# A change to a kernel

A Trainium2 kernel in Tile for eight cores. Each change is traced through the code before it is run; then its result is given, and at the end why.

## The inputs

From the reference program:

~~~python
D_MODEL = 1024
BATCH = 1
SEQ = 512
DEPTH = 2
N_MIXERS = 2
DN_HEADS = 8
DN_HEAD_DIM = 128
DN_INNER = DN_HEADS * DN_HEAD_DIM
DN_CONV = 4
DN_CHUNK = 64
DN_IN_COLS = 4 * DN_INNER + 2 * DN_HEADS
CV_WIDTH = 31
MEM_LEN = 256
XA_HEADS = 4
XA_HEAD_DIM = D_MODEL // XA_HEADS
D_FF = 4 * D_MODEL
N_DN_LAYERS = (DEPTH + 1) // 2
N_CV_LAYERS = DEPTH // 2
RMS_EPS = 1e-6
LN_EPS = 1e-5
kernel_name = "hybrid_deltanet_conformer_xattn_trunk"
~~~

The reference program's inputs, by name, type and shape, before any split over the cores:

~~~text
x: bfloat16 [1, 512, 1024]
mem: bfloat16 [1, 256, 1024]
dn_norm: bfloat16 [1, 1024]
dn_w_in: bfloat16 [1, 1024, 4112]
dn_w_conv: bfloat16 [1, 4, 3072]
dn_a_log: bfloat16 [1, 8]
dn_dt_bias: bfloat16 [1, 8]
dn_out_norm: bfloat16 [1, 128]
dn_w_out: bfloat16 [1, 1024, 1024]
cv_norm: bfloat16 [1, 1024]
cv_w_pw1: bfloat16 [1, 1024, 2048]
cv_b_pw1: bfloat16 [1, 2048]
cv_w_dw: bfloat16 [1, 31, 1024]
cv_b_dw: bfloat16 [1, 1024]
cv_ln_g: bfloat16 [1, 1024]
cv_ln_b: bfloat16 [1, 1024]
cv_w_pw2: bfloat16 [1, 1024, 1024]
cv_b_pw2: bfloat16 [1, 1024]
xa_norm: bfloat16 [2, 1024]
xa_mem_norm: bfloat16 [2, 1024]
xa_w_q: bfloat16 [2, 1024, 1024]
xa_w_kv: bfloat16 [2, 1024, 2048]
xa_w_o: bfloat16 [2, 1024, 1024]
mlp_norm: bfloat16 [2, 1024]
mlp_w_up: bfloat16 [2, 1024, 4096]
mlp_w_down: bfloat16 [2, 4096, 1024]
final_norm: bfloat16 [1024]
~~~

## The kernel

This version passes the check below. Parts that the changes do not touch are left out, as marked.

~~~python
from concourse import bass, mybir
F16 = mybir.dt.float16
BF = mybir.dt.bfloat16
F32 = mybir.dt.float32
AF = mybir.ActivationFunctionType
OP = mybir.AluOpType
AX = mybir.AxisListType
GROUPS = [list(range(8))]
C8 = ("core_a", "core_b", "hbm")
P = 128
def input_shard_spec():
    return {
        "dn_a_log": (None, C8),
        "dn_dt_bias": (None, C8),
        "dn_w_out": (None, None, C8),
        "cv_norm": (None, C8),
        "cv_w_dw": (None, None, C8),
        "cv_b_dw": (None, C8),
        "cv_ln_g": (None, C8),
        "cv_ln_b": (None, C8),
        "cv_w_pw2": (None, None, C8),
        "cv_b_pw2": (None, C8),
# ... lines 23 to 28 left out
def kernel(tc, ins, outs):
    nc = tc.nc
    out = outs[0]
    V, G, T = nc.vector, nc.gpsimd, nc.tensor
    class Act:
        def __init__(self):
            self.load, self.seen = None, []
        def _dep(self, a, b):
            tc.add_manual_dep(a.ins, b.ins.name, mybir.DependencyInfo(mybir.DependencyClass.NoSync, mybir.DependencyReason.DATA), reason="table order")
        def preload(self, name):
            i = nc.scalar.preload_act_table_set(name)
            for s in self.seen:
                self._dep(i, s)
            self.load, self.seen = i, []
        def activation(self, *a, **k):
            i = nc.scalar.activation(*a, **k)
            if a[2] in (AF.Ln, AF.Exp, AF.Silu, AF.Tanh):
                self._dep(i, self.load)
                self.seen.append(i)
            return i
        def copy(self, *a, **k):
            return nc.scalar.copy(*a, **k)
    A = Act()
    A.preload("natural_log_exp_and_others")
    pid = nc.partition_id()
    head = pid // 2
    MM = 0.131
    XCH = 3.0
    import contextlib
    es = contextlib.ExitStack()
    with es:
        W = es.enter_context(tc.sbuf_pool(name="W", bufs=1))
        R = es.enter_context(tc.sbuf_pool(name="R", bufs=2))
        R1 = es.enter_context(tc.sbuf_pool(name="R1", bufs=1))
        X = es.enter_context(tc.sbuf_pool(name="X", bufs=1))
        TF = es.enter_context(tc.sbuf_pool(name="TF", bufs=12))
        TH = es.enter_context(tc.sbuf_pool(name="TH", bufs=4))
        PP = es.enter_context(tc.psum_pool(name="PP", bufs=8))
        EN = mybir.EngineType
        es.enter_context(tc.manual_schedule(engines={EN.SP}))
        KB = 1024
        def ps(shape=(P, 512), dt=F32):
            return PP.tile(list(shape), dt, name="ps")
        def tf():
            return TF.tile([P, 256], F32, name="tf")
        def th(dt):
            return TH.tile([P, 256], dt, name="th")
        def hxt(h):
            return R.tile([P, 2080], F16, name=f"hx{h}")
        def rx8(t):
            return t[:, 0:2048].rearrange("p (r f) -> p r f", r=8)
        def bc(ap, n):
            return ap.unsqueeze(1).broadcast_to([ap.shape[0], n, ap.shape[1]])
        def kp(ap):
            return ap.rearrange("(k p) f -> p k f", p=P)
        def w(shape, dt, name):
            return W.tile(shape, dt, name=name)
        d = w
        def sl(t):
            return slice(t * P, (t + 1) * P)
        HS = [slice(0, 256), slice(256, 512)]
        dma = nc.sync.dma_start
        xr = X.tile([P, 4, 1024], BF, name="xr", offset=0)
        xh = X.tile([P, 8, 512], F16, name="xh", offset=8 * KB)
        win = X.tile([P, 4, 8, P], BF, name="win", offset=16 * KB)
        memr = X.tile([P, 2, 1024], BF, name="memr", offset=24 * KB)
# ... lines 95 to 100 left out
        def row(which, name, ap, n):
            c = cnt[which]
            rp[name] = (which, c)
            dma(out=(rows, rows2)[which][c:c + n, :], in_=ap)
            cnt[which] += n
        def r128(ap):
            return ap.rearrange("l (k p) -> (l k) p", p=P)
        wba = w([P, 8, 2], BF, "wba")
        sc2 = w([P, 2], BF, "sc2")
        w_in = ins["dn_w_in"][0]
        def load_x(t):
            dma(out=xr[:, t, :], in_=ins["x"][0, t * P:(t + 1) * P, :])
        def load_in(j):
            dma(out=win[:, j], in_=kp(w_in[:, bass.ds(pid * P + 1024 * j, P)]))
# ... lines 115 to 144 left out
        def load_xa(l):
            wkv[l] = w([P, 2, 8, 256], BF, "wkv")
            for j in range(2):
                dma(out=wkv[l][:, j], in_=kp(ins["xa_w_kv"][l][:, bass.ds(head * 256 + 1024 * j, 256)]))
                if j == 0:
                    wq[l] = w([P, 8, 256], BF, "wq")
                    dma(out=wq[l][:], in_=kp(ins["xa_w_q"][l][:, bass.ds(head * 256, 256)]))
        def load_o(l, **at):
            wo[l] = (X if at else W).tile([P, 8, P], BF, name=f"wo{l}", **at)
            dma(out=wo[l][:], in_=kp(ins["xa_w_o"][l]))
        def load_mlp(l, *at):
            wup[l] = X.tile([P, 8, 512], BF, name=f"wup{l}", offset=at[0]) if at else w([P, 8, 512], BF, f"wup{l}")
            dma(out=wup[l][:], in_=kp(ins["mlp_w_up"][l]))
            wdn[l] = X.tile([P, 4, 1024], BF, name=f"wdn{l}", offset=at[1]) if at else w([P, 4, 1024], BF, f"wdn{l}")
            dma(out=wdn[l][:], in_=kp(ins["mlp_w_down"][l]))
# ... lines 160 to 168 left out
        def blockdiag(tile, b):
            G.memset(tile[:], 1.0)
            n = P // b
            t3 = tile[:].rearrange("p (n b) -> p n b", b=b)
            G.affine_select(out=t3, in_=t3, pattern=[[-b, n], [0, b]], compare_op=OP.is_ge, fill=0.0, base=0, channel_multiplier=1)
            G.affine_select(out=t3, in_=t3, pattern=[[b, n], [0, b]], compare_op=OP.is_ge, fill=0.0, base=b - 1, channel_multiplier=-1)
        idb = w([P, P], BF, "idb")
        G.memset(idb[:], 1.0)
        G.affine_select(out=idb[:], in_=idb[:], pattern=[[-1, P]], compare_op=OP.is_equal, fill=0.0, base=0, channel_multiplier=1)
        id16 = w([P, P], F16, "id16")
        V.tensor_copy(out=id16[:], in_=idb[:])
        idf = w([P, P], F32, "idf")
        V.tensor_copy(out=idf[:], in_=idb[:])
# ... lines 182 to 192 left out
        e6, e5, ln16, qsc = (cst[:, i:i + 1] for i in range(4))
        triu = d([P, P], F32, "triu")
        G.memset(triu[:], 1.0)
        G.affine_select(out=triu[:], in_=triu[:], pattern=[[1, P]], compare_op=OP.is_ge, fill=0.0, base=0, channel_multiplier=-1)
        madd = d([P, P], F32, "madd")
        G.memset(madd[:], 0.0)
        G.affine_select(out=madd[:], in_=madd[:], pattern=[[1, P]], compare_op=OP.is_ge, fill=-1e30, base=0, channel_multiplier=-1)
# ... lines 200 to 213 left out
        pre = [d([P, 516], F16, f"pre{j}") for j in range(3)]
# ... lines 215 to 219 left out
        def params(rw_):
            pt = ps((P, P), BF)
            T.transpose(pt[:, :], rw_[:, :], idb[:])
            prm = w([P, P], F32, f"prm{len(prms)}")
            V.tensor_copy(out=prm[:], in_=pt[:])
            prms.append(prm)
        def col(name, i=0, n=1):
            which, c = rp[name]
            return prms[which][:, c + i:c + i + n]
        scf = w([P, 2], F32, "scf")
        nal = d([P, 1], F32, "nal")
        hres = w([P, 512], F32, "hres")
        cdiag = d([P, 12, P], BF, "cdiag")
        ddiag = w([P, 31, P], BF, "ddiag")
        dn = [{}, {}]
        def t2(h, dt, name):
            dn[h][name] = d([P, 256], dt, f"{name}{h}")
            return dn[h][name]
        def v2(ap):
            return ap[:].rearrange("p (t f) -> p t f", f=P)
        def xpart(h):
            ssx = d([P, 2], F32, f"ssx{h}")
            for i in range(2):
                t = 2 * h + i
                pk = ps((P, 1024), BF)
                for k in range(8):
                    T.transpose(pk[:, sl(k)], xr[:, t, sl(k)], idb[:])
                if t == 0:
                    params(rows)
                jk = R1.tile([P, 8, 256], F16, name="part0")
                if t != 1:
                    A.activation(jk[:, 0:4, :], xr[:, t, :].rearrange("p (a b) -> p a b", a=4), AF.Square, accum_out=ssx[:, i:i + 1])
                else:
                    V.scalar_tensor_tensor(out=jk[:, 0:4, :], in0=xr[:, t, :].rearrange("p (a b) -> p a b", a=4), scalar=1.0, in1=xr[:, t, :].rearrange("p (a b) -> p a b", a=4), op0=OP.mult, op1=OP.mult, accum_out=ssx[:, i:i + 1])
                V.tensor_tensor(out=xh[:, 0:5, sl(t)], in0=pk[:, 0:640].rearrange("p (k f) -> p k f", f=P), in1=col("dng", 0, 5).unsqueeze(2).broadcast_to([P, 5, P]), op=OP.mult)
                for k in range(5, 8):
                    A.activation(xh[:, k, sl(t)], pk[:, sl(k)], AF.Copy, scale=col("dng", k))
                yield 0.7, 0.8
            psx = ps((P, 256))
            for i in range(2):
                T.matmul(psx[:, sl(i)], lhsT=ssx[:, i:i + 1].broadcast_to([P, P]), rhs=idf[:], start=True, stop=True)
            rx = t2(h, F32, "rx")
            A.activation(rx[:], psx[:], AF.Ln, bias=e6, scale=1.0 / 1024)
            A.activation(rx[:], rx[:], AF.Exp, scale=-0.5)
            rxc = d([P, 2], F32, f"rxc{h}")
            A.activation(rxc[:], ssx[:], AF.Ln, bias=e6, scale=1.0 / 1024)
            A.activation(rxc[:], rxc[:], AF.Exp, scale=-0.5)
            dn[h]["rxc"] = rxc
            yield 0.5, 0.5, f"x{h}"
        def proj_in(h, j):
            pj = ps((P, 256))
            for k in range(8):
                T.matmul(pj[:], lhsT=win[:, j, k, :], rhs=xh[:, k, HS[h]], start=(k == 0), stop=(k == 7))
            return pj
        def conv_silu(h, j, nm, dt):
            pj = proj_in(h, j)
            if h == 0:
                for i in range(4):
                    V.tensor_scalar(out=cdiag[:, 4 * j + i, :], in0=idb[:], scalar1=col(f"conv{j}", i), scalar2=None, op0=OP.mult)
            V.tensor_tensor(out=pre[j][:, 4 + 256 * h:260 + 256 * h], in0=pj[:], in1=dn[h]["rx"][:], op=OP.mult)
            yield 8 * MM, 0.7
            pc = ps((P, 256))
            for i in range(4):
                T.matmul(pc[:], lhsT=cdiag[:, 4 * j + i, :], rhs=pre[j][:, 1 + i + 256 * h:257 + i + 256 * h], start=(i == 0), stop=(i == 3))
            yield 4 * MM, 0.2
            sg = tf()
            V.tensor_scalar(out=sg[:], in0=pc[:], scalar1=-40.0, scalar2=None, op0=OP.max)
            sigm(sg)
            o = dn[h][nm] = tf() if dt == F32 else t2(h, dt, nm)
            V.tensor_tensor(out=o[:], in0=pc[:], in1=sg[:], op=OP.mult)
            yield 0, 2.2
        def sigm(sg):
            A.activation(sg[:], sg[:], AF.Exp, scale=-1.0)
            A.activation(sg[:], sg[:], AF.Ln, bias=1.0)
            A.activation(sg[:], sg[:], AF.Exp, scale=-1.0)
        def l2(h, nm, bias, E):
            src = dn[h][nm]
            sq = th(BF)
            A.activation(sq[:], src[:], AF.Square)
            yield 0, 0.4
            p = ps((P, 256))
            T.matmul(p[:], lhsT=onesb[:], rhs=sq[:], start=True, stop=True)
            r = tf()
            A.activation(r[:], p[:], AF.Ln, bias=e6)
            if bias is None:
                A.activation(r[:], r[:], AF.Exp, scale=-0.5)
            else:
                A.activation(r[:], r[:], AF.Exp, scale=-0.5, bias=bias)
            n = t2(h, F16, nm + "n")
            E.tensor_tensor(out=n[:], in0=src[:], in1=r[:], op=OP.mult)
            yield MM, 1.3
        def gates(h):
            D_ = dn[h]
            yield f"x{h}"
            if h == 0:
                V.tensor_copy(out=scf[:], in_=sc2[:])
                A.activation(nal[:], scf[:, 1:2], AF.Exp)
            pab = ps((P, 2, 2))
            for i in range(2):
                for k in range(8):
                    T.matmul(pab[:, i, :], lhsT=xh[:, k, sl(2 * h + i)], rhs=wba[:, k, :], start=(k == 0), stop=(k == 7))
            ab = d([P, 2, 2], F32, f"ab{h}")
            V.tensor_tensor(out=ab[:], in0=pab[:], in1=D_["rxc"][:].unsqueeze(2).broadcast_to([P, 2, 2]), op=OP.mult)
            sp, sp2, g_, ncol = (d([P, 2], F32, f"{n}{h}") for n in ("sp", "sp2", "g_", "ncol"))
            beta = d([P, 2], F32, f"beta{h}")
            A.activation(sp[:], ab[:, :, 1], AF.Abs, bias=scf[:, 0:1])
            V.tensor_scalar(out=beta[:], in0=ab[:, :, 0], scalar1=-80.0, scalar2=None, op0=OP.max)
            A.activation(sp[:], sp[:], AF.Exp, scale=-1.0)
            A.activation(sp[:], sp[:], AF.Ln, bias=1.0)
            A.activation(beta[:], beta[:], AF.Exp, scale=-1.0)
            V.tensor_scalar(out=sp2[:], in0=ab[:, :, 1], scalar1=scf[:, 0:1], scalar2=0.0, op0=OP.add, op1=OP.max)
            V.tensor_tensor(out=sp[:], in0=sp[:], in1=sp2[:], op=OP.add)
            V.tensor_scalar(out=g_[:], in0=sp[:], scalar1=nal[:], scalar2=-1.0, op0=OP.mult, op1=OP.mult)
            V.tensor_scalar(out=beta[:], in0=beta[:], scalar1=1.0, scalar2=None, op0=OP.add)
            V.reciprocal(out=beta[:], in_=beta[:])
            yield 0.8, 2.0
            pgb = ps((P, 256))
            for i in range(2):
                T.matmul(pgb[:, sl(i)], lhsT=g_[:, i:i + 1].broadcast_to([P, P]), rhs=triu[:], start=True, stop=True)
            pgc = ps((P, 2))
            T.matmul(pgc[:], lhsT=triu[:], rhs=g_[:], start=True, stop=True)
            pbb = ps((P, 256))
            for i in range(2):
                T.matmul(pbb[:, sl(i)], lhsT=beta[:, i:i + 1].broadcast_to([P, P]), rhs=idf[:], start=True, stop=True)
            V.tensor_scalar(out=ncol[:], in0=pgc[:], scalar1=-1.0, scalar2=None, op0=OP.mult)
            E_ = tf()
            V.tensor_tensor(out=v2(E_), in0=v2(pgb), in1=bc(madd[:], 2), op=OP.add)
            dT = t2(h, F16, "dT")
            for i in range(2):
                A.activation(dT[:, sl(i)], E_[:, sl(i)], AF.Exp, bias=ncol[:, i:i + 1])
            dTb = t2(h, F16, "dTb")
            V.scalar_tensor_tensor(out=dTb[:], in0=pbb[:], scalar=-1.0, in1=dT[:], op0=OP.mult, op1=OP.mult)
            egc = t2(h, F32, "egc")
            A.activation(egc[:], pgb[:], AF.Exp)
            eg = d([P, 6], F32, f"eg{h}")
            A.activation(eg[:, 0:2], ncol[:], AF.Exp, scale=-1.0)
            V.tensor_tensor(out=eg[:, 2:4], in0=v2(pgb)[:, :, 127], in1=ncol[:], op=OP.add)
            A.activation(eg[:, 2:4], eg[:, 2:4], AF.Exp)
            V.scalar_tensor_tensor(out=eg[:, 4:6], in0=eg[:, 0:2], scalar=-1.0, in1=beta[:], op0=OP.mult, op1=OP.mult)
            D_["eg"], D_["beta"] = eg, beta
            yield 1.4, 1.2, f"g{h}"
        def qside(h):
            yield f"x{h}"
            yield from conv_silu(h, 0, "q", F32)
            yield from l2(h, "q", qsc, G)
            yield f"kn{h}"
            qd = t2(h, F16, "qd")
            G.tensor_tensor(out=qd[:], in0=dn[h]["qn"][:], in1=dn[h]["egc"][:], op=OP.mult)
            pai = ps((P, 256))
            for i in range(2):
                T.matmul(pai[:, sl(i)], lhsT=dn[h]["kn"][:, sl(i)], rhs=dn[h]["qn"][:, sl(i)], start=True, stop=True)
            ai = t2(h, F16, "ai")
            V.tensor_tensor(out=ai[:], in0=pai[:], in1=dn[h]["dT"][:], op=OP.mult)
            yield 0.2, 0.6, f"q{h}"
        def kside(h):
            yield f"kn{h}"
            yield f"g{h}"
            eg = dn[h]["eg"]
            pkt = ps((P, 256), F16)
            for i in range(2):
                T.transpose(pkt[:, sl(i)], dn[h]["kn"][:, sl(i)], id16[:])
            kgT, kdT = t2(h, F16, "kgT"), t2(h, F16, "kdT")
            for i in range(2):
                A.activation(kgT[:, sl(i)], pkt[:, sl(i)], AF.Copy, scale=eg[:, 4 + i:5 + i])
                V.tensor_scalar(out=kdT[:, sl(i)], in0=pkt[:, sl(i)], scalar1=eg[:, 2 + i:3 + i], scalar2=None, op0=OP.mult)
            yield 0.2, 0.8, f"kg{h}"
        def vside(h):
            yield f"x{h}"
            yield from conv_silu(h, 2, "v", F16)
            yield f"g{h}"
            pvt = ps((P, 256), F16)
            for i in range(2):
                T.transpose(pvt[:, sl(i)], dn[h]["v"][:, sl(i)], id16[:])
            vbT = t2(h, F16, "vbT")
            for i in range(2):
                V.tensor_scalar(out=vbT[:, sl(i)], in0=pvt[:, sl(i)], scalar1=dn[h]["beta"][:, i:i + 1], scalar2=None, op0=OP.mult)
            yield 0.2, 0.8, f"v{h}"
        def zside(h):
            yield f"x{h}"
            pz = proj_in(h, 3)
            zr = tf()
            V.tensor_tensor(out=zr[:], in0=pz[:], in1=dn[h]["rx"][:], op=OP.mult)
            sg = tf()
            G.tensor_scalar(out=sg[:], in0=zr[:], scalar1=-40.0, scalar2=0.0, op0=OP.max, op1=OP.add)
            sigm(sg)
            zs = t2(h, F32, "zs")
            G.tensor_tensor(out=zs[:], in0=zr[:], in1=sg[:], op=OP.mult)
            yield 8 * MM, 2.5, f"z{h}"
        state = {}
        def delta(h):
            D_ = dn[h]
            yield from xpart(h)
            yield from conv_silu(h, 1, "k", F32)
            yield from l2(h, "k", None, V)
            yield 0, 0, f"kn{h}"
            yield f"g{h}"
            kn = D_["kn"]
            pU = ps((P, 256))
            for i in range(2):
                T.matmul(pU[:, sl(i)], lhsT=kn[:, sl(i)], rhs=kn[:, sl(i)], start=True, stop=True)
            U = t2(h, F16, "U")
            V.tensor_tensor(out=U[:], in0=pU[:], in1=D_["dTb"][:], op=OP.mult)
            Fs = {}
            for b in (1, 2, 4, 8, 16, 32, 64):
                f = t2(h, F16, f"F{b}_")
                (V if b in (1, 2) else G).tensor_tensor(out=v2(f), in0=v2(U), in1=bc(lvl[b][:], 2), op=OP.mult)
                Fs[b] = f
            def pairs(nm):
                return [[d([P, P], F16, f"{nm}{j}_{2 * h + i}") for i in range(2)] for j in range(2)]
            def evac(i, out, p):
                if i == 0:
                    V.tensor_copy(out=out[:], in_=p[:])
                else:
                    A.copy(out[:], p[:])
            Z, TT, Vt = pairs("Z"), pairs("T"), pairs("V")
            for i in range(2):
                V.tensor_tensor(out=Z[0][i][:], in0=id16[:], in1=Fs[1][:, sl(i)], op=OP.add)
            yield 0.2, 1.3
            for i in range(2):
# ... lines 439 to 443 left out
            for b in (2, 4, 8, 16, 32, 64):
# ... lines 445 to 451 left out
                for i in range(2):
                    p = ps((P, P))
                    T.matmul(p[:], lhsT=Vt[cur][i][:], rhs=Z[cur][i][:], start=True, stop=True)
                    if b < 64:
                        p2 = ps((P, P))
                        T.matmul(p2[:], lhsT=Z[cur][i][:], rhs=Vt[cur][i][:], start=True, stop=True)
                        evac(i, TT[nx][i], p2)
                    evac(i, Z[nx][i], p)
                yield 0.28, 0.65
                cur = nx
            Zf = Z[cur]
            yield f"kg{h}"
            yield f"v{h}"
            wT = [d([P, P], F16, f"wT{h}{i}") for i in range(2)]
            for i in range(2):
                p = ps((P, P))
                T.matmul(p[:], lhsT=D_["kgT"][:, sl(i)], rhs=Zf[i][:], start=True, stop=True)
                A.copy(wT[i][:], p[:])
            po = ps((P, 256))
            for i in range(2):
                t = 2 * h + i
                pv = ps((P, P))
                T.matmul(pv[:], lhsT=Zf[i][:], rhs=D_["vbT"][:, sl(i)], start=True, stop=(t == 0))
                if i == 0 and t > 0:
                    yield 0.3, 0
                    yield "S1"
                if t > 0:
                    S16, Sf = state["S"]
                    T.matmul(pv[:], lhsT=wT[i][:], rhs=S16[:], start=False, stop=True)
                vn = d([P, P], F16, f"vn{t}")
                V.tensor_copy(out=vn[:], in_=pv[:])
# ... lines 483 to 487 left out
                if t < 3:
# ... lines 489 to 492 left out
                    if t == 0:
                        V.tensor_copy(out=S16n[:], in_=pS[:])
                        A.copy(Sn[:], pS[:])
                    else:
                        gl = D_["egc"][:, i * P + 127:i * P + 128]
                        V.scalar_tensor_tensor(out=S16n[:], in0=Sf[:], scalar=gl, in1=pS[:], op0=OP.mult, op1=OP.add)
                        V.scalar_tensor_tensor(out=Sn[:], in0=Sf[:], scalar=gl, in1=pS[:], op0=OP.mult, op1=OP.add)
                    state["S"] = (S16n, Sn)
                T.matmul(po[:, sl(i)], lhsT=vn[:], rhs=D_["ai"][:, sl(i)], start=(t == 0), stop=True)
                yield 0.2, 0.45, f"S{t}"
            osq = th(BF)
            A.activation(osq[:], po[:], AF.Square)
            yield f"z{h}"
            oz = tf()
            V.scalar_tensor_tensor(out=oz[:], in0=po[:], scalar=col("dno"), in1=D_["zs"][:], op0=OP.mult, op1=OP.mult)
            yield 0, 0.5
            pq = ps((P, 256))
            T.matmul(pq[:], lhsT=onesb[:], rhs=osq[:], start=True, stop=True)
            ro = tf()
            A.activation(ro[:], pq[:], AF.Ln, bias=e6, scale=1.0 / 128)
            A.activation(ro[:], ro[:], AF.Exp, scale=-0.5)
            og = R.tile([P, 256], F16, name=f"pay{h}")
            V.tensor_tensor(out=og[:], in0=oz[:], in1=ro[:], op=OP.mult)
            D_["og"] = og
        KA, VM = {}, {}
        mm = {}
        def memprep():
            ssm = d([P, 2], F32, "ssm")
            for t in range(2):
                jk = R1.tile([P, 8, 256], F16, name="part0")
# ... lines 523 to 543 left out
        def memside(l):
            if l == 0:
                yield from memprep()
            mn = w([P, 8, 256], F16, "mn")
            for k in range(8):
                G.tensor_scalar(out=mn[:, k, :], in0=mm["memT"][:, k, :], scalar1=col("memg", 8 * l + k), scalar2=1.0, op0=OP.mult, op1=OP.mult)
            wqT = X.tile([P, 2, 1024], BF, name=f"wqT{l}", offset=24 * KB)
            for j in range(2):
                p = ps((P, 1024), BF)
                for k in range(8):
                    T.transpose(p[:, sl(k)], wq[l][:, k, sl(j)], idb[:])
                for i in range(2):
                    (V.tensor_copy if i else A.copy)(wqT[:, j, i * 512:(i + 1) * 512], p[:, i * 512:(i + 1) * 512])
                yield 0.6, 0.3
            KT = w([P, 2, 256], F16, "KT")
            for j in range(2):
                p = ps((P, 256))
                for k in range(8):
                    T.matmul(p[:], lhsT=wkv[l][:, 0, k, sl(j)], rhs=mn[:, k, :], start=(k == 0), stop=(k == 7))
                V.tensor_tensor(out=KT[:, j, :], in0=p[:], in1=mm["rmb"][:], op=OP.mult)
                yield 8 * MM, 0.3
            Vm = w([P, 2, 256], F16, f"Vm{l}")
            Am = w([P, 8, 256], F16, f"Am{l}")
            KA[l], VM[l] = Am, Vm
            for m in range(2):
                p = ps((P, 256))
                for k in range(8):
                    T.matmul(p[:], lhsT=mn[:, k, sl(m)], rhs=wkv[l][:, 1, k, :], start=(k == 0), stop=(k == 7))
                A.activation(Vm[:, m, :], p[:], AF.Copy, scale=mm["rmc"][:, m:m + 1])
                yield 8 * MM, 0.3
            for k in range(8):
                p = ps((P, 256))
                for j in range(2):
                    T.matmul(p[:], lhsT=wqT[:, j, sl(k)], rhs=KT[:, j, :], start=(j == 0), stop=(j == 1))
                if k % 2:
                    V.tensor_scalar(out=Am[:, k, :], in0=p[:], scalar1=col("xag", 8 * l + k), scalar2=None, op0=OP.mult)
                else:
                    A.activation(Am[:, k, :], p[:], AF.Copy, scale=col("xag", 8 * l + k))
                yield 2 * MM, 0.3
            yield 0, 0.3, f"mem{l}"
        def memory():
            yield 0, 9.0
            params(rows2)
            hr = ps((P, 512), BF)
            for t in range(4):
                T.transpose(hr[:, sl(t)], xc[:, t, :], idb[:])
            V.tensor_copy(out=hres[:], in_=hr[:])
            yield 0.3, 0.5, "hres"
            yield from memside(0)
            for j in range(31):
                G.tensor_scalar(out=ddiag[:, j, :], in0=idb[:], scalar1=col("dw", j), scalar2=1.0, op0=OP.mult, op1=OP.mult)
            yield "xa1"
            yield from memside(1)
        late = {}
        def loads():
            yield "x0"
            yield "x1"
            for n in ("k", "q", "v", "z", "g"):
                for h in range(2):
                    yield f"{n}{h}" if n != "k" else f"kn{h}"
            load_mlp(1, 0, 8 * KB)
            late["pw1"] = pw1 = X.tile([P, 2, 8, P], BF, name="pw1", offset=16 * KB)
            for j in range(2):
                dma(out=pw1[:, j], in_=kp(ins["cv_w_pw1"][0][:, bass.ds(pid * P + 1024 * j, P)]))
            late["pw2"] = pw2 = X.tile([P, 8, P], BF, name="pw2", offset=20 * KB)
            dma(out=pw2[:], in_=kp(ins["cv_w_pw2"][0]))
            load_o(1, offset=22 * KB)
            yield 0, 0, "loads"
            yield "mem0"
            load_xa(1)
            yield 0, 6.0, "xa1"
        def exchange(h, parts):
            with tc.collective(replica_groups=GROUPS, shared_outs=[p[0] for p in parts], sems=len(parts), stream=f"s{h}") as cc:
                incs = []
                for i, (dst, src, kind, pat) in enumerate(parts):
# ... lines 619 to 621 left out
        AGP = "R p f -> S p R f"
        A2AP = "R p S f -> S p R f"
        ROWP = "R p f -> S (R p) f"
        def gather(h, src):
            dst = rx8(hxt(h))
            exchange(h, [(dst, src, "repeat", AGP)])
            return dst
        def half(h):
            hv = hres[:, HS[h]]
            def proj(src, wt, pair=False):
                p = ps((P, 256))
                for k in range(8):
# ... lines 634 to 639 left out
            def send(p, base, gain=None, scaled=None):
                pay = R.tile([P, 256], F16, name=f"pay{h}")
# ... lines 642 to 651 left out
                rw = R1.tile([1, 512], F32, name=f"rw{h}")
                A.copy(rw[:, 0:256], pr[:])
                hx = rx8(hxt(h))
                rr = R1.tile([8, 512], F32, name=f"rr{h}")
# ... lines 656 to 665 left out
            def scaled_res(gain):
                t = R1.tile([P, 256], F32, name=f"hg{h}")
                V.tensor_scalar(out=t[:], in0=hv, scalar1=gain, scalar2=None, op0=OP.mult)
                return t
            def xattn(l):
                hx, rr = st["hx"], st["rr"]
                p = ps((P, 256))
                for k in range(8):
                    T.matmul(p[:], lhsT=hx[:, k, bass.ds(ppar * P, P)], rhs=KA[l][:, k, :], start=(k == 0), stop=(k == 7))
                rsel = R1.tile([8, P], F32, name=f"rsel{h}")
                V.tensor_copy(out=rsel[:], in_=rr[:, bass.ds(vpar * P, P)])
                p2 = ps((P, 1))
                T.matmul(p2[:], lhsT=rsel[:], rhs=onesf[0:8, 0:1], start=True, stop=True)
                rs = R1.tile([P, 4], F32, name=f"rs{h}")
                A.activation(rs[:, 0:1], p2[:], AF.Ln, bias=e6, scale=1.0 / 1024)
                A.activation(rs[:, 0:1], rs[:, 0:1], AF.Exp, scale=-0.5, bias=ln16)
                V.reduce_max(out=rs[:, 1:2], in_=p[:], axis=AX.X)
                V.tensor_scalar(out=rs[:, 2:3], in0=rs[:, 1:2], scalar1=rs[:, 0:1], scalar2=-1.0, op0=OP.mult, op1=OP.mult)
                pe = R1.tile([P, 256], F16, name=f"pe{h}")
                A.activation(pe[:], p[:], AF.Exp, scale=rs[:, 0:1], bias=rs[:, 2:3], accum_out=rs[:, 3:4])
                iv = R1.tile([P, 1], F32, name=f"iv{h}")
                V.reciprocal(out=iv[:], in_=rs[:, 3:4])
                dg = R1.tile([P, P], F16, name=f"dg{h}")
                V.tensor_scalar(out=dg[:], in0=id16[:], scalar1=iv[:], scalar2=None, op0=OP.mult)
                yield 8 * MM + 0.1, 2.2
                ptr = ps((P, 256))
                for m in range(2):
                    T.matmul(ptr[:, sl(m)], lhsT=pe[:, sl(m)], rhs=dg[:], start=True, stop=True)
                pT_ = R1.tile([P, 256], F16, name=f"pT{h}")
                V.tensor_copy(out=pT_[:], in_=ptr[:])
                hg = scaled_res(col("mlpg", l))
                yield MM, 0.7
                po_ = ps((P, 256))
                for j in range(2):
                    for m in range(2):
                        T.matmul(po_[:, sl(j)], lhsT=VM[l][:, m, sl(j)], rhs=pT_[:, sl(m)], start=(m == 0), stop=(m == 1))
                po16 = R.tile([P, 256], F16, name=f"pay{h}")
                A.copy(po16[:], po_[:])
                ao = gather(h, po16[:])
                yield 2 * MM, XCH
                p = proj(ao, wo[l], pair=True)
                yield 8 * MM, 0.2
                yield from send(p, hv, col("mlpg", l), hg[:])
            def up(l):
                hx, rr = st["hx"], st["rr"]
                mid = R1.tile([P, 4, 256], F16, name=f"mid{h}")
                rb = None
                for m2 in range(2):
# ... lines 714 to 720 left out
                    ur = R1.tile([P, 2, 256], F32, name=f"ur{h}")
# ... lines 722 to 725 left out
            def mlp(l, gain):
                mid = yield from up(l)
                part = R1.tile([P, 8, 256], F16, name=f"part{h}")
# ... lines 729 to 747 left out
            def proj_sum(x8):
                p = ps((P, 256))
                for k in range(8):
                    T.matmul(p[:], lhsT=id16[:], rhs=x8[:, k, :], start=(k == 0), stop=(k == 7))
                return p
            def conv():
# ... lines 754 to 769 left out
                hb = R1.tile([P, 256], F32, name=f"hg{h}")
# ... lines 771 to 783 left out
                rw = R1.tile([1, 512], F32, name=f"rw{h}")
                A.copy(rw[:], pst[:])
                rr2 = R1.tile([8, 512], F32, name=f"rr{h}")
# ... lines 787 to 805 left out
                y = R.tile([P, 256], F16, name=f"pay{h}")
# ... lines 807 to 812 left out
            def last_mlp(l):
                mid = yield from up(l)
                part = R1.tile([P, 8, 256], F16, name=f"part{h}")
# ... lines 816 to 834 left out
                yf = R1.tile([P, 2, 65], F32, name=f"yf{h}")
# ... lines 836 to 839 left out
                fx = R.tile([P, 1040], F32, name=f"hx{h}")
# ... lines 841 to 844 left out
                rf = R1.tile([P, 2], F32, name=f"rf{h}")
# ... lines 846 to 848 left out
                yo = X.tile([P, 2, 8, P], BF, name=f"yo{h}", offset=(16 + 4 * h) * KB)
# ... lines 850 to 855 left out
            yield from delta(h)
            ao = gather(h, dn[h]["og"][:])
            yield 0, 1.5 + XCH
            yield "hres"
            p = proj(ao, wout)
            yield 8 * MM, 0.2
            yield from send(p, hv)
            yield "mem0"
            yield from xattn(0)
            yield from mlp(0, col("cvg"))
            yield "loads"
            yield from conv()
            yield "mem1"
            yield from xattn(1)
            yield from last_mlp(1)
        def merge(gens):
            ready, t = {i: 0.0 for i in range(len(gens))}, 0.0
            done, held = {}, {}
            while ready:
                t = max(t, min(ready.values()))
                i = min(i for i in ready if ready[i] <= t)
                try:
                    r = next(gens[i])
                except StopIteration:
                    del ready[i]
                    continue
                if isinstance(r, str):
                    if r in done:
                        ready[i] = max(t, done[r])
                    else:
                        held.setdefault(r, []).append(i)
                        del ready[i]
                    continue
                t += r[0]
                ready[i] = t + r[1]
                if len(r) > 2:
                    done[r[2]] = t + r[1]
                    for j in held.pop(r[2], []):
                        ready[j] = done[r[2]]
        h0, h1 = half(0), half(1)
        merge([h0, gates(0), kside(0), vside(0), qside(0), h1, gates(1), kside(1), vside(1), qside(1), zside(0), zside(1), loads(), memory()])
~~~

## The check

Each version is built for the chip and then run in the instruction-level simulator with its race detector on. The run must end, and the outputs must be finite and agree with the reference within bounds. A version can fail by a data race, a semaphore race, a deadlock, NaN or inf, wrong values, a read of memory that it has not written, or a refusal by the build. The simulator fills memory that was never written with NaN and refuses most reads of bytes that still belong to an earlier tile. Tile gives a tile its slot at its first write; tiles of one tag take their slots in the order in which the code first writes them, while other ready work may be reordered; a deadlock over slots is found when the kernel is built. The race detector takes semaphore waits and drains, with what follows from them, as order. Queue order serves between TensorE's matmuls and transposes, except in the row-tile case below; on another engine it does not order a compute instruction's write after an earlier compute instruction's read, whatever the distance. It also counts as data races, when nothing orders them, two engines on one PSUM bank and 32-partition quadrant, reads included; two matmuls from different row tiles of one tiling mode into one bank and quadrant; and two Pool instructions in which different Q7 cores both read or both write the same 16 partitions, the cores being counted from each operand's start partition. A wait on an engine's compute instruction covers its earlier compute instructions. Most reads of SBUF or PSUM bytes last written under another tensor's name are refused, padding included.

## Change 1, to the kernel above

~~~diff
--- before.py
+++ after.py
@@ -61,7 +61,8 @@
         R = es.enter_context(tc.sbuf_pool(name="R", bufs=2))
         R1 = es.enter_context(tc.sbuf_pool(name="R1", bufs=1))
         X = es.enter_context(tc.sbuf_pool(name="X", bufs=1))
-        TF = es.enter_context(tc.sbuf_pool(name="TF", bufs=12))
+        TF = es.enter_context(tc.sbuf_pool(name="TF", bufs=8))
+        TW = es.enter_context(tc.sbuf_pool(name="TW", bufs=4))
         TH = es.enter_context(tc.sbuf_pool(name="TH", bufs=4))
         PP = es.enter_context(tc.psum_pool(name="PP", bufs=8))
         EN = mybir.EngineType
@@ -71,6 +72,8 @@
             return PP.tile(list(shape), dt, name="ps")
         def tf():
             return TF.tile([P, 256], F32, name="tf")
+        def tw():
+            return TW.tile([P, 512], F32, name="tw")
         def th(dt):
             return TH.tile([P, 256], dt, name="th")
         def hxt(h):
@@ -232,13 +235,21 @@
         cdiag = d([P, 12, P], BF, "cdiag")
         ddiag = w([P, 31, P], BF, "ddiag")
         dn = [{}, {}]
+        al = {}
         def t2(h, dt, name):
             dn[h][name] = d([P, 256], dt, f"{name}{h}")
             return dn[h][name]
+        def t4(dt, name, tag=None):
+            t = al[name] = R1.tile([P, 512], dt, name=tag) if tag else d([P, 512], dt, name)
+            for h in range(2):
+                dn[h][name] = t[:, HS[h]]
+            return t
         def v2(ap):
             return ap[:].rearrange("p (t f) -> p t f", f=P)
+        rx = t4(F32, "rx", "mid0")
+        rxc = d([P, 4], F32, "rxc")
+        ssx = d([P, 4], F32, "ssx")
         def xpart(h):
-            ssx = d([P, 2], F32, f"ssx{h}")
             for i in range(2):
                 t = 2 * h + i
                 pk = ps((P, 1024), BF)
@@ -246,82 +257,72 @@
                     T.transpose(pk[:, sl(k)], xr[:, t, sl(k)], idb[:])
                 if t == 0:
                     params(rows)
-                jk = R1.tile([P, 8, 256], F16, name="part0")
-                if t != 1:
-                    A.activation(jk[:, 0:4, :], xr[:, t, :].rearrange("p (a b) -> p a b", a=4), AF.Square, accum_out=ssx[:, i:i + 1])
+                jk = R1.tile([P, 8, 256], F16, name="part0" if t % 2 else "part1")
+                xv = xr[:, t, :].rearrange("p (a b) -> p a b", a=4)
+                if t % 2 == 0:
+                    A.activation(jk[:, 0:4, :], xv, AF.Square, accum_out=ssx[:, t:t + 1])
                 else:
-                    V.scalar_tensor_tensor(out=jk[:, 0:4, :], in0=xr[:, t, :].rearrange("p (a b) -> p a b", a=4), scalar=1.0, in1=xr[:, t, :].rearrange("p (a b) -> p a b", a=4), op0=OP.mult, op1=OP.mult, accum_out=ssx[:, i:i + 1])
+                    V.scalar_tensor_tensor(out=jk[:, 0:4, :], in0=xv, scalar=1.0, in1=xv, op0=OP.mult, op1=OP.mult, accum_out=ssx[:, t:t + 1])
                 V.tensor_tensor(out=xh[:, 0:5, sl(t)], in0=pk[:, 0:640].rearrange("p (k f) -> p k f", f=P), in1=col("dng", 0, 5).unsqueeze(2).broadcast_to([P, 5, P]), op=OP.mult)
                 for k in range(5, 8):
                     A.activation(xh[:, k, sl(t)], pk[:, sl(k)], AF.Copy, scale=col("dng", k))
                 yield 0.7, 0.8
+        def xscale(h):
             psx = ps((P, 256))
             for i in range(2):
-                T.matmul(psx[:, sl(i)], lhsT=ssx[:, i:i + 1].broadcast_to([P, P]), rhs=idf[:], start=True, stop=True)
-            rx = t2(h, F32, "rx")
-            A.activation(rx[:], psx[:], AF.Ln, bias=e6, scale=1.0 / 1024)
-            A.activation(rx[:], rx[:], AF.Exp, scale=-0.5)
-            rxc = d([P, 2], F32, f"rxc{h}")
-            A.activation(rxc[:], ssx[:], AF.Ln, bias=e6, scale=1.0 / 1024)
-            A.activation(rxc[:], rxc[:], AF.Exp, scale=-0.5)
-            dn[h]["rxc"] = rxc
-            yield 0.5, 0.5, f"x{h}"
-        def proj_in(h, j):
-            pj = ps((P, 256))
+                T.matmul(psx[:, sl(i)], lhsT=ssx[:, 2 * h + i:2 * h + i + 1].broadcast_to([P, P]), rhs=idf[:], start=True, stop=True)
+            A.activation(rx[:, HS[h]], psx[:], AF.Ln, bias=e6, scale=1.0 / 1024)
+            A.activation(rx[:, HS[h]], rx[:, HS[h]], AF.Exp, scale=-0.5)
+        def proj_in(cs, j):
+            pj = ps((P, cs.stop - cs.start))
             for k in range(8):
-                T.matmul(pj[:], lhsT=win[:, j, k, :], rhs=xh[:, k, HS[h]], start=(k == 0), stop=(k == 7))
+                T.matmul(pj[:], lhsT=win[:, j, k, :], rhs=xh[:, k, cs], start=(k == 0), stop=(k == 7))
             return pj
-        def conv_silu(h, j, nm, dt):
-            pj = proj_in(h, j)
-            if h == 0:
-                for i in range(4):
-                    V.tensor_scalar(out=cdiag[:, 4 * j + i, :], in0=idb[:], scalar1=col(f"conv{j}", i), scalar2=None, op0=OP.mult)
-            V.tensor_tensor(out=pre[j][:, 4 + 256 * h:260 + 256 * h], in0=pj[:], in1=dn[h]["rx"][:], op=OP.mult)
-            yield 8 * MM, 0.7
-            pc = ps((P, 256))
+        def make_cdiag(E, j):
             for i in range(4):
-                T.matmul(pc[:], lhsT=cdiag[:, 4 * j + i, :], rhs=pre[j][:, 1 + i + 256 * h:257 + i + 256 * h], start=(i == 0), stop=(i == 3))
-            yield 4 * MM, 0.2
-            sg = tf()
+                E.tensor_scalar(out=cdiag[:, 4 * j + i, :], in0=idb[:], scalar1=col(f"conv{j}", i), scalar2=1.0, op0=OP.mult, op1=OP.mult)
+        def conv_silu(cs, j, pj, sg, out):
+            n = cs.stop - cs.start
+            V.tensor_tensor(out=pre[j][:, 4 + cs.start:4 + cs.stop], in0=pj[:], in1=rx[:, cs], op=OP.mult)
+            yield 0, 0.7
+            pc = ps((P, n))
+            for i in range(4):
+                T.matmul(pc[:], lhsT=cdiag[:, 4 * j + i, :], rhs=pre[j][:, 1 + i + cs.start:1 + i + cs.stop], start=(i == 0), stop=(i == 3))
+            yield n / 64 * MM, 0.2
             V.tensor_scalar(out=sg[:], in0=pc[:], scalar1=-40.0, scalar2=None, op0=OP.max)
             sigm(sg)
-            o = dn[h][nm] = tf() if dt == F32 else t2(h, dt, nm)
-            V.tensor_tensor(out=o[:], in0=pc[:], in1=sg[:], op=OP.mult)
+            V.tensor_tensor(out=out[:], in0=pc[:], in1=sg[:], op=OP.mult)
             yield 0, 2.2
         def sigm(sg):
             A.activation(sg[:], sg[:], AF.Exp, scale=-1.0)
             A.activation(sg[:], sg[:], AF.Ln, bias=1.0)
             A.activation(sg[:], sg[:], AF.Exp, scale=-1.0)
-        def l2(h, nm, bias, E):
-            src = dn[h][nm]
-            sq = th(BF)
+        def l2(src, sq, r, n, bias, E):
             A.activation(sq[:], src[:], AF.Square)
             yield 0, 0.4
-            p = ps((P, 256))
+            p = ps(tuple(src.shape))
             T.matmul(p[:], lhsT=onesb[:], rhs=sq[:], start=True, stop=True)
-            r = tf()
             A.activation(r[:], p[:], AF.Ln, bias=e6)
             if bias is None:
                 A.activation(r[:], r[:], AF.Exp, scale=-0.5)
             else:
                 A.activation(r[:], r[:], AF.Exp, scale=-0.5, bias=bias)
-            n = t2(h, F16, nm + "n")
             E.tensor_tensor(out=n[:], in0=src[:], in1=r[:], op=OP.mult)
             yield MM, 1.3
-        def gates(h):
-            D_ = dn[h]
-            yield f"x{h}"
-            if h == 0:
-                V.tensor_copy(out=scf[:], in_=sc2[:])
-                A.activation(nal[:], scf[:, 1:2], AF.Exp)
-            pab = ps((P, 2, 2))
-            for i in range(2):
+        ALL = slice(0, 512)
+        def gates():
+            yield "x1"
+            V.tensor_copy(out=scf[:], in_=sc2[:])
+            A.activation(nal[:], scf[:, 1:2], AF.Exp)
+            A.activation(rxc[:], ssx[:], AF.Ln, bias=e6, scale=1.0 / 1024)
+            A.activation(rxc[:], rxc[:], AF.Exp, scale=-0.5)
+            pab = ps((P, 4, 2))
+            for i in range(4):
                 for k in range(8):
-                    T.matmul(pab[:, i, :], lhsT=xh[:, k, sl(2 * h + i)], rhs=wba[:, k, :], start=(k == 0), stop=(k == 7))
-            ab = d([P, 2, 2], F32, f"ab{h}")
-            V.tensor_tensor(out=ab[:], in0=pab[:], in1=D_["rxc"][:].unsqueeze(2).broadcast_to([P, 2, 2]), op=OP.mult)
-            sp, sp2, g_, ncol = (d([P, 2], F32, f"{n}{h}") for n in ("sp", "sp2", "g_", "ncol"))
-            beta = d([P, 2], F32, f"beta{h}")
+                    T.matmul(pab[:, i, :], lhsT=xh[:, k, sl(i)], rhs=wba[:, k, :], start=(k == 0), stop=(k == 7))
+            ab = d([P, 4, 2], F32, "ab")
+            V.tensor_tensor(out=ab[:], in0=pab[:], in1=rxc[:].unsqueeze(2).broadcast_to([P, 4, 2]), op=OP.mult)
+            sp, sp2, g_, ncol, beta = (d([P, 4], F32, n) for n in ("sp", "sp2", "g_", "ncol", "beta"))
             A.activation(sp[:], ab[:, :, 1], AF.Abs, bias=scf[:, 0:1])
             V.tensor_scalar(out=beta[:], in0=ab[:, :, 0], scalar1=-80.0, scalar2=None, op0=OP.max)
             A.activation(sp[:], sp[:], AF.Exp, scale=-1.0)
@@ -332,93 +333,116 @@
             V.tensor_scalar(out=g_[:], in0=sp[:], scalar1=nal[:], scalar2=-1.0, op0=OP.mult, op1=OP.mult)
             V.tensor_scalar(out=beta[:], in0=beta[:], scalar1=1.0, scalar2=None, op0=OP.add)
             V.reciprocal(out=beta[:], in_=beta[:])
-            yield 0.8, 2.0
-            pgb = ps((P, 256))
-            for i in range(2):
+            yield 1.4, 2.0
+            pgb = ps()
+            for i in range(4):
                 T.matmul(pgb[:, sl(i)], lhsT=g_[:, i:i + 1].broadcast_to([P, P]), rhs=triu[:], start=True, stop=True)
-            pgc = ps((P, 2))
+            pgc = ps((P, 4))
             T.matmul(pgc[:], lhsT=triu[:], rhs=g_[:], start=True, stop=True)
-            pbb = ps((P, 256))
-            for i in range(2):
+            pbb = ps()
+            for i in range(4):
                 T.matmul(pbb[:, sl(i)], lhsT=beta[:, i:i + 1].broadcast_to([P, P]), rhs=idf[:], start=True, stop=True)
             V.tensor_scalar(out=ncol[:], in0=pgc[:], scalar1=-1.0, scalar2=None, op0=OP.mult)
-            E_ = tf()
-            V.tensor_tensor(out=v2(E_), in0=v2(pgb), in1=bc(madd[:], 2), op=OP.add)
-            dT = t2(h, F16, "dT")
-            for i in range(2):
+            E_ = tw()
+            V.tensor_tensor(out=v2(E_), in0=v2(pgb), in1=bc(madd[:], 4), op=OP.add)
+            dT = t4(F16, "dT")
+            for i in range(4):
                 A.activation(dT[:, sl(i)], E_[:, sl(i)], AF.Exp, bias=ncol[:, i:i + 1])
-            dTb = t2(h, F16, "dTb")
+            dTb = t4(F16, "dTb")
             V.scalar_tensor_tensor(out=dTb[:], in0=pbb[:], scalar=-1.0, in1=dT[:], op0=OP.mult, op1=OP.mult)
-            egc = t2(h, F32, "egc")
+            yield 2.4, 1.0, "g"
+            egc = t4(F32, "egc", "ur1")
             A.activation(egc[:], pgb[:], AF.Exp)
-            eg = d([P, 6], F32, f"eg{h}")
-            A.activation(eg[:, 0:2], ncol[:], AF.Exp, scale=-1.0)
-            V.tensor_tensor(out=eg[:, 2:4], in0=v2(pgb)[:, :, 127], in1=ncol[:], op=OP.add)
-            A.activation(eg[:, 2:4], eg[:, 2:4], AF.Exp)
-            V.scalar_tensor_tensor(out=eg[:, 4:6], in0=eg[:, 0:2], scalar=-1.0, in1=beta[:], op0=OP.mult, op1=OP.mult)
-            D_["eg"], D_["beta"] = eg, beta
-            yield 1.4, 1.2, f"g{h}"
-        def qside(h):
-            yield f"x{h}"
-            yield from conv_silu(h, 0, "q", F32)
-            yield from l2(h, "q", qsc, G)
+            eg = d([P, 12], F32, "eg")
+            A.activation(eg[:, 0:4], ncol[:], AF.Exp, scale=-1.0)
+            V.tensor_tensor(out=eg[:, 4:8], in0=v2(pgb)[:, :, 127], in1=ncol[:], op=OP.add)
+            A.activation(eg[:, 4:8], eg[:, 4:8], AF.Exp)
+            V.scalar_tensor_tensor(out=eg[:, 8:12], in0=eg[:, 0:4], scalar=-1.0, in1=beta[:], op0=OP.mult, op1=OP.mult)
+            al["eg"], al["beta"] = eg, beta
+            yield 0, 1.0, "eg"
+        def qside():
+            yield "x1"
+            make_cdiag(G, 0)
+            pj = proj_in(ALL, 0)
+            yield 16 * MM, 0.3
+            q = tw()
+            yield from conv_silu(ALL, 0, pj, tw(), q)
+            qn = t4(F16, "qn")
+            yield from l2(q, d([P, 512], BF, "sqq"), tw(), qn, qsc, G)
+            yield "eg"
+            qd = t4(F16, "qd")
+            state["gate"] = G.tensor_tensor(out=qd[:], in0=qn[:], in1=al["egc"][:], op=OP.mult)
+            yield 0, 0.5, "qd"
+        def attn(h):
+            yield "qd"
             yield f"kn{h}"
-            qd = t2(h, F16, "qd")
-            G.tensor_tensor(out=qd[:], in0=dn[h]["qn"][:], in1=dn[h]["egc"][:], op=OP.mult)
             pai = ps((P, 256))
             for i in range(2):
                 T.matmul(pai[:, sl(i)], lhsT=dn[h]["kn"][:, sl(i)], rhs=dn[h]["qn"][:, sl(i)], start=True, stop=True)
             ai = t2(h, F16, "ai")
-            V.tensor_tensor(out=ai[:], in0=pai[:], in1=dn[h]["dT"][:], op=OP.mult)
+            V.tensor_tensor(out=ai[:], in0=pai[:], in1=dn[h]["dT"], op=OP.mult)
             yield 0.2, 0.6, f"q{h}"
         def kside(h):
             yield f"kn{h}"
-            yield f"g{h}"
-            eg = dn[h]["eg"]
+            yield "eg"
+            eg = al["eg"]
             pkt = ps((P, 256), F16)
             for i in range(2):
                 T.transpose(pkt[:, sl(i)], dn[h]["kn"][:, sl(i)], id16[:])
             kgT, kdT = t2(h, F16, "kgT"), t2(h, F16, "kdT")
             for i in range(2):
-                A.activation(kgT[:, sl(i)], pkt[:, sl(i)], AF.Copy, scale=eg[:, 4 + i:5 + i])
-                V.tensor_scalar(out=kdT[:, sl(i)], in0=pkt[:, sl(i)], scalar1=eg[:, 2 + i:3 + i], scalar2=None, op0=OP.mult)
+                t = 2 * h + i
+                if t > 0:
+                    A.activation(kgT[:, sl(i)], pkt[:, sl(i)], AF.Copy, scale=eg[:, 8 + t:9 + t])
+                if t < 3:
+                    V.tensor_scalar(out=kdT[:, sl(i)], in0=pkt[:, sl(i)], scalar1=eg[:, 4 + t:5 + t], scalar2=None, op0=OP.mult)
             yield 0.2, 0.8, f"kg{h}"
-        def vside(h):
-            yield f"x{h}"
-            yield from conv_silu(h, 2, "v", F16)
-            yield f"g{h}"
-            pvt = ps((P, 256), F16)
-            for i in range(2):
-                T.transpose(pvt[:, sl(i)], dn[h]["v"][:, sl(i)], id16[:])
-            vbT = t2(h, F16, "vbT")
-            for i in range(2):
-                V.tensor_scalar(out=vbT[:, sl(i)], in0=pvt[:, sl(i)], scalar1=dn[h]["beta"][:, i:i + 1], scalar2=None, op0=OP.mult)
-            yield 0.2, 0.8, f"v{h}"
-        def zside(h):
-            yield f"x{h}"
-            pz = proj_in(h, 3)
-            zr = tf()
-            V.tensor_tensor(out=zr[:], in0=pz[:], in1=dn[h]["rx"][:], op=OP.mult)
-            sg = tf()
-            G.tensor_scalar(out=sg[:], in0=zr[:], scalar1=-40.0, scalar2=0.0, op0=OP.max, op1=OP.add)
+        def vside():
+            yield "x1"
+            make_cdiag(G, 2)
+            pj = proj_in(ALL, 2)
+            yield 16 * MM, 0.3
+            v = t4(F16, "v")
+            yield from conv_silu(ALL, 2, pj, tw(), v)
+            yield "g"
+            pvt = ps((P, 512), F16)
+            for i in range(4):
+                T.transpose(pvt[:, sl(i)], v[:, sl(i)], id16[:])
+            vbT = t4(F16, "vbT")
+            for i in range(4):
+                V.tensor_scalar(out=vbT[:, sl(i)], in0=pvt[:, sl(i)], scalar1=al["beta"][:, i:i + 1], scalar2=None, op0=OP.mult)
+            yield 0.4, 1.0, "v"
+        def zside():
+            yield "x1"
+            pz = proj_in(ALL, 3)
+            zr, sg = tw(), tw()
+            V.tensor_tensor(out=zr[:], in0=pz[:], in1=rx[:], op=OP.mult)
+            V.tensor_scalar(out=sg[:], in0=zr[:], scalar1=-40.0, scalar2=None, op0=OP.max)
             sigm(sg)
-            zs = t2(h, F32, "zs")
+            zs = t4(F32, "zs", "ur0")
             G.tensor_tensor(out=zs[:], in0=zr[:], in1=sg[:], op=OP.mult)
-            yield 8 * MM, 2.5, f"z{h}"
+            yield 16 * MM, 3.5, "z"
         state = {}
         def delta(h):
             D_ = dn[h]
             yield from xpart(h)
-            yield from conv_silu(h, 1, "k", F32)
-            yield from l2(h, "k", None, V)
+            yield 0, 0, f"x{h}"
+            pj = proj_in(HS[h], 1)
+            xscale(h)
+            if h == 0:
+                make_cdiag(V, 1)
+            yield 8 * MM + 0.5, 0.6
+            k_ = tf()
+            yield from conv_silu(HS[h], 1, pj, tf(), k_)
+            yield from l2(k_, th(BF), tf(), t2(h, F16, "kn"), None, V)
             yield 0, 0, f"kn{h}"
-            yield f"g{h}"
+            yield "g"
             kn = D_["kn"]
             pU = ps((P, 256))
             for i in range(2):
                 T.matmul(pU[:, sl(i)], lhsT=kn[:, sl(i)], rhs=kn[:, sl(i)], start=True, stop=True)
             U = t2(h, F16, "U")
-            V.tensor_tensor(out=U[:], in0=pU[:], in1=D_["dTb"][:], op=OP.mult)
+            V.tensor_tensor(out=U[:], in0=pU[:], in1=D_["dTb"], op=OP.mult)
             Fs = {}
             for b in (1, 2, 4, 8, 16, 32, 64):
                 f = t2(h, F16, f"F{b}_")
@@ -461,9 +485,9 @@
                 cur = nx
             Zf = Z[cur]
             yield f"kg{h}"
-            yield f"v{h}"
+            yield "v"
             wT = [d([P, P], F16, f"wT{h}{i}") for i in range(2)]
-            for i in range(2):
+            for i in range(1 - h, 2):
                 p = ps((P, P))
                 T.matmul(p[:], lhsT=D_["kgT"][:, sl(i)], rhs=Zf[i][:], start=True, stop=True)
                 A.copy(wT[i][:], p[:])
@@ -502,9 +526,9 @@
                 yield 0.2, 0.45, f"S{t}"
             osq = th(BF)
             A.activation(osq[:], po[:], AF.Square)
-            yield f"z{h}"
+            yield "z"
             oz = tf()
-            V.scalar_tensor_tensor(out=oz[:], in0=po[:], scalar=col("dno"), in1=D_["zs"][:], op0=OP.mult, op1=OP.mult)
+            V.scalar_tensor_tensor(out=oz[:], in0=po[:], scalar=col("dno"), in1=D_["zs"], op0=OP.mult, op1=OP.mult)
             yield 0, 0.5
             pq = ps((P, 256))
             T.matmul(pq[:], lhsT=onesb[:], rhs=osq[:], start=True, stop=True)
@@ -590,7 +614,8 @@
             V.tensor_copy(out=hres[:], in_=hr[:])
             yield 0.3, 0.5, "hres"
             yield from memside(0)
-            for j in range(31):
+            with tc.issue_after(state["gate"].ins):
+              for j in range(31):
                 G.tensor_scalar(out=ddiag[:, j, :], in0=idb[:], scalar1=col("dw", j), scalar2=1.0, op0=OP.mult, op1=OP.mult)
             yield "xa1"
             yield from memside(1)
@@ -598,9 +623,8 @@
         def loads():
             yield "x0"
             yield "x1"
-            for n in ("k", "q", "v", "z", "g"):
-                for h in range(2):
-                    yield f"{n}{h}" if n != "k" else f"kn{h}"
+            for n in ("kn0", "kn1", "q0", "q1", "v", "z", "g"):
+                yield n
             load_mlp(1, 0, 8 * KB)
             late["pw1"] = pw1 = X.tile([P, 2, 8, P], BF, name="pw1", offset=16 * KB)
             for j in range(2):
@@ -868,14 +892,15 @@
             yield "mem1"
             yield from xattn(1)
             yield from last_mlp(1)
-        def merge(gens):
+        def merge(gens, boost):
             ready, t = {i: 0.0 for i in range(len(gens))}, 0.0
             done, held = {}, {}
             while ready:
                 t = max(t, min(ready.values()))
                 i = min(i for i in ready if ready[i] <= t)
                 try:
-                    r = next(gens[i])
+                    with tc.high_priority(offset=boost[i]):
+                        r = next(gens[i])
                 except StopIteration:
                     del ready[i]
                     continue
@@ -893,4 +918,5 @@
                     for j in held.pop(r[2], []):
                         ready[j] = done[r[2]]
         h0, h1 = half(0), half(1)
-        merge([h0, gates(0), kside(0), vside(0), qside(0), h1, gates(1), kside(1), vside(1), qside(1), zside(0), zside(1), loads(), memory()])
+        order = [(h0, 4000), (gates(), 3900), (kside(0), 3800), (vside(), 3000), (qside(), 3000), (attn(0), 3000), (h1, 2000), (kside(1), 2000), (attn(1), 2000), (zside(), 2000), (loads(), 1000), (memory(), 1000)]
+        merge([g for g, _ in order], [b for _, b in order])
~~~

### Trace

1. The diff in order.
- Pools: TF 12→8 slots, new TW with 4 slots of [P,512] F32 (tag "tw").
- `t4` makes full-width tiles, with halves as `dn[h][name]`. `rx` takes R1 tag "mid0", `egc` "ur1", `zs` "ur0". `rxc` and `ssx` become [P,4].
- `xpart`: `jk` alternates part1/part0, and its scale part moves to `xscale(h)`, called from `delta`.
- `proj_in` and `conv_silu` take column slices, and `l2` takes its tiles. `make_cdiag` is new.
- `gates`, `qside`, `vside` and `zside` become single 512-column generators. `attn(h)` is new, and the signals become "g", "eg", "v", "z", "qd".
- `kside` skips kgT for t=0 and kdT for t=3. The wT loop starts at `1 - h`.
- ddiag is put under `tc.issue_after(state["gate"].ins)`.
- `merge` gets boosts and a new generator order.

2. Tag sizes. `rx` is 512×4 = 2048 bytes, and mid0 is 4×256×2 = 2048. `egc` and `zs` are 2048 each, and `ur` is 2×256×4 = 2048. The shared tags do not grow. TF loses 4×1 KiB and TW adds 4×2 KiB. The whole total cannot be formed from the printed lines.

3. PSUM shapes. `ps((P, 512))` in F32 is 2 KiB, one bank. pvt in F16 with 512 columns is 1 KiB. `pab` holds 32 bytes, and each of its four groups uses its own columns and finishes before the next begins. A later `start=True` clears bits and not data, as the Trainium skill's page "PSUM — Partial Sum Buffer" states, so finished groups stand.

4. Operands on Pool. `make_cdiag(G, 2)` reads idb and prm, both in SBUF. qside's `G.tensor_tensor` reads `qn` and `egc`, in SBUF. zside's clamp is on `V`, and its multiply on `G` reads zr and sg in SBUF. No Pool operand is in PSUM.

5. wT and kgT. For h=0 the loop runs over i=1 only. kgT is written for t=1 there, and for t=2,3 with h=1. Use of wT is under `if t > 0`. The unwritten kgT half (t=0) is not read by that loop. kdT at t=3 would be used under `if t < 3`, partly left out.

6. Late reuse of tags. `zs` is read by `oz` in both deltas, and ur0 is next written in h0's `up(0)`, after a gather with `yield 0, 1.5 + XCH`, then `yield "mem0"`. delta(1)'s `oz` does not depend on h0's `up`, so no cycle appears. `egc` is last read by delta(1)'s `gl`, before h1's own `up` writes ur1.

7. TW order: seven first writes (E_, three `sg`, q, r, zr) over four slots. E_ ends with dT, and each `sg` ends with its multiply. The tile q outlives its `sg` until the qn product. By the time r is needed, E_ and an `sg` can be free, so no circular wait shows.

8. The moved write of `rx`. It is written only in `xscale(h)`: `A.activation(rx[:, HS[h]], psx[:], AF.Ln, ...)`. In `delta` the signal now comes first: `yield 0, 0, f"x{h}"`, then `pj = proj_in(HS[h], 1)`, then `xscale(h)`. Before, the signal followed the write. vside waits on "x1" and then reads `rx[:, cs]` with cs = 0:512. Does the code order put xscale(1) before that read? `merge` decides this, picking `min(i for i in ready if ready[i] <= t)`: the lowest index and not the earliest ready. The indices are h0 0, gates 1, kside0 2, vside 3, qside 4, attn0 5, h1 6, zside 9, loads 10, memory 11.

9. First trips of `merge`.
- t=0: h0 does t=0; t=0.7, ready 1.5. gates, kside, vside, qside and attn are held.
- t=0.7: h1 does t=2; t=1.4, ready 2.2. zside and loads are held; memory ready 10.4.
- t=1.5: h0 does t=1; t=2.2, ready 3.0.
- t=2.2: h1 does t=3; t=2.9, ready 3.7.
- t=3.0: h0 signals "x0", is still lowest, and runs proj_in(0:256), xscale(0), make_cdiag(V,1). The yield is 8×0.131+0.5 = 1.548, so t=4.548, ready 5.148.
- t=4.548: h1 signals "x1" and stays ready at 4.548. gates, vside, qside and zside become ready at 4.548.

10. Middle trips.
- gates (1): yield 1.4, 2.0; t=5.948, ready 7.948.
- h0 (0): `conv_silu` multiplies with rx[:, 0:256], written. Yield 0, 0.7; ready 6.648.
- vside (3): cdiag, proj_in(ALL, 2), yield 2.096, 0.3; t=8.044, ready 8.344.
- h0: pc matmuls, yield 0.524, 0.2; t=8.568, ready 8.768.
- gates: pgb to dTb, yield 2.4, 1.0, "g"; t=10.968, ready 11.968.
- h0: sg and k_, yield 0, 2.2; ready 13.168.
- Now t=10.968. The ready ones are vside 8.344, qside 4.548, h1 4.548, zside and loads. The lowest index is vside (3).

11. vside therefore runs `V.tensor_tensor(out=pre[j][:, 4 + cs.start:4 + cs.stop], in0=pj[:], in1=rx[:, cs], op=OP.mult)` over all 512 columns while h1 has not been stepped since its "x1". Could xscale(1) have come any other way? `rx` has no other printed writer, and `xscale(1)` stands only after that yield in delta(1). Removing the gates trip does not help either: at t=8.568 vside (8.344) already precedes h1 by index.

12. What follows at run time? Tile builds dependencies from the order in which the code issues accesses. The read of rx[:, 256:512] precedes the write, so xscale(1)'s write becomes a write after a read, and waits for it. High priority on h1 (2000, against 3000 for vside) cannot reverse that edge. The slot exists, since xscale(0) wrote columns 0:256. `rx` is the first printed holder of mid0 in code order, so columns 256:512 hold bytes never written. The product goes to pre[2], columns 260:516.

13. Remaining places. jk: part1 for even t on ScalarE and part0 for odd t on VectorE, each a whole tile written over its first half. ssx columns 0..3 are all written before "x1" (h0 finished t=1 before it), so gates' read of ssx is covered. `state["gate"]` is set by qside; memory, at index 11, reaches the ddiag loop only after all of memside(0). The rest of delta and send is left out and not needed here.

14. Weighing. Space and tag reuse show no fault in the printed lines. The rx fault is fixed by the arithmetic of `merge`, on every schedule: the second half of `rx` is read before its only writer is issued. NaN in v would be a consequence, but the read of unwritten memory comes first. The forecast is a failure by a read of memory never written, with NaN as the nearest other naming.

Verdict before the run: it reads memory that it has not written, or goes out of bounds (chance of passing: 4 in 100).

### Result

The version read memory that it had not written, or went out of bounds.

~~~text
concourse.bass_interp.WorkerFailure: Worker process crashed during simulation: 1 (exit code 1), 2 (exit code 1), 3 (exit code 1), 4 (exit code 1), 5 (exit code 1), 6 (exit code 1), 7 (exit code 1), 8 (exit code 1)
Worker 1 raised RuntimeError: Attempt to read data for sbuf tensor mid0_267 (id: 54) accessed memory that's partially uninitialized
(The other workers' errors are in this exception's `raised`, and on stderr.)
~~~

## Trying a fix

Steps 8 to 11 hold the fault. The message's `mid0_267` is the [P, 512] tile `rx`, tag "mid0"; "partially uninitialized" is its columns 256:512, read by vside before `xscale(1)` is issued. The change put the signal "x1" first. The repair can place each `xscale(h)` ahead of `f"x{h}"`, which also covers qside and zside.

~~~diff
--- before.py
+++ after.py
@@ -427,7 +427,7 @@
             D_ = dn[h]
             yield from xpart(h)
+            xscale(h)
             yield 0, 0, f"x{h}"
             pj = proj_in(HS[h], 1)
-            xscale(h)
             if h == 0:
                 make_cdiag(V, 1)
~~~

Both halves of `rx` are now issued before "x1" releases any 512-column reader, and all yields keep their numbers, so `merge` keeps the order of trips that already built. Only each `psx` moves ahead in the order of the eight "ps" slots; its readers follow at once and depend on `ssx` alone, so no slot cycle appears. The crash may have hidden a race or another fault in left-out lines, which is the remaining risk. Chance of passing: 82 in 100.

The patched version passed the check.

The run confirms that placing `xscale(h)` ahead of the signal closes the read, and that no second fault stood behind it in this check; the patched version was not run on a chip. The patch cures the fault without a new wait in `merge`. It gives up one detail of the change: each half's K projection was issued before its `psx` matmuls and now comes after them.

## Why change 1 failed

The deciding rule is that Tile takes dependencies from the order in which the code issues accesses, so a write issued later can only wait for the read, never feed it. Here `merge` sets that order, and a signal vouches only for what its generator has issued by then. Before the change, `xpart` gave the signal after both activations on that half's `rx`, and the readers took one half each. gates may keep "x1" in either order, for it reads `ssx` and not `rx`.

The fault would be real on a chip too (not run): the multiply would use whatever bytes SBUF held.

The trace in hindsight. One list in step 10 is short: at t=10.968 memory, ready at 10.4 by step 9, is ready as well. Its index is 11, so vside is still the pick and nothing that follows changes. Steps 8 to 12 decided the case. The recount agrees: 1.548 for h0's yield, 2.096 for vside's projection, 0.524 for the convolution, and t=4.548, 5.948, 8.044, 8.568 and 10.968 in turn; columns 260:516 of `pre[2]` follow from 4 + 256 and 4 + 512.

The first result settles two doubts. The version reached simulation, so the space total that step 2 could not form fitted, and the build found no slot cycle such as steps 6 and 7 tested. Steps 5 and 13 rested partly on left-out lines of delta (the use of `kdT`); the patched version leaves those lines as they were and passes.

To carry over. When a generator's ready signal is moved ahead of work it used to cover, list every tile that the waiting generators read and step the merge order by index to see whether each write is issued before those reads.
